# A change to a kernel

A Trainium2 kernel in Tile. Each change is traced through the code before it is run; then its result is given, and at the end why.

## The inputs

From the reference program:

~~~python
D_MODEL = 2048
BATCH = 1
SEQ = 512
DEPTH = 1
DEC_BATCH = 1
DEC_SEQ = 256
PAST_LEN = 128
MIX_WIDTH = D_MODEL
F_WIDTH = MIX_WIDTH // 2
F_GROUPS = 8
F_CH = F_WIDTH // F_GROUPS
A_WIDTH = MIX_WIDTH - F_WIDTH
HEAD_DIM = 64
N_Q_HEADS = A_WIDTH // HEAD_DIM
N_KV_HEADS = 4
GQA_GROUP = N_Q_HEADS // N_KV_HEADS
KV_WIDTH = N_KV_HEADS * HEAD_DIM
IN_WIDTH = F_WIDTH + A_WIDTH + 2 * KV_WIDTH
WINDOW = 128
BLOCK = 128
ROPE_THETA = 10000.0
D_FF = 4 * D_MODEL
EPS = 1e-6
NEG_INF = -1e30
kernel_name = "hymba_fnet_swa_encoder"
_drawn_inputs = setup_inputs
def setup_inputs(seed: int = 0) -> dict:
    key = jax.random.key(seed)
    ks = jax.random.split(key, 16)
    f32 = jnp.float32
    nrm = lambda k, shape, s: jax.random.normal(k, shape, f32) * s
    return {
        'x_prompt': nrm(ks[0], (BATCH, SEQ, D_MODEL), 1.0),
        'x_sample': nrm(ks[1], (DEC_BATCH, DEC_SEQ, D_MODEL), 1.0),
        'ln_mix_g': 1.0 + nrm(ks[2], (DEPTH, D_MODEL), 0.02),
        'w_in': nrm(ks[3], (DEPTH, D_MODEL, IN_WIDTH), D_MODEL ** -0.5),
        'w_fourier': nrm(ks[4], (DEPTH, F_GROUPS, F_CH, F_CH), F_CH ** -0.5),
        'attn_sink': nrm(ks[5], (DEPTH, N_Q_HEADS), 0.5),
        'out_norm_fourier_g': 1.0 + nrm(ks[6], (DEPTH, F_WIDTH), 0.02),
        'out_norm_attn_g': 1.0 + nrm(ks[7], (DEPTH, A_WIDTH), 0.02),
        'w_out': nrm(ks[8], (DEPTH, MIX_WIDTH, D_MODEL), MIX_WIDTH ** -0.5),
        'ln_mlp_g': 1.0 + nrm(ks[9], (DEPTH, D_MODEL), 0.02),
        'w_up': nrm(ks[10], (DEPTH, D_MODEL, D_FF), D_MODEL ** -0.5),
        'w_down': nrm(ks[11], (DEPTH, D_FF, D_MODEL), D_FF ** -0.5),
        'ln_final_g': 1.0 + nrm(ks[12], (D_MODEL,), 0.02),
    }
def setup_inputs(seed=0):
    import zlib
    import numpy as np
    out = dict(_drawn_inputs(seed))
    spreads = {}
    factors = {'attn_sink': 8.0,
     'out_norm_fourier_g': 5.141,
     'out_norm_attn_g': 5.351,
     'ln_mlp_g': 3.671,
     'ln_final_g': 2.914}
    for name, (base, spread) in spreads.items():
        noise = np.random.default_rng([zlib.crc32(name.encode()), seed]).standard_normal(out[name].shape)
        drawn = base * np.exp(spread * noise) if base else spread * noise
        out[name] = __import__('jax').numpy.asarray(drawn.astype(out[name].dtype))
    for name, factor in factors.items():
        out[name] = (out[name] * factor).astype(out[name].dtype)
    return out
~~~

## The kernel

This version passes the check below. Parts that the changes do not touch are left out, as marked.

~~~python
import heapq
import math
from contextlib import ExitStack
import numpy as np
import concourse.bass as bass
import concourse.tile as tile
from concourse import mybir
from concourse._compat import with_exitstack
F32 = mybir.dt.float32
F32R = mybir.dt.float32r
BF16 = mybir.dt.bfloat16
AF = mybir.ActivationFunctionType
ALU = mybir.AluOpType
AX = mybir.AxisListType
PSUM = bass.MemoryType.PSUM
DRAM = bass.MemoryType.DRAM
P = 128
D = 2048
SEQ = 512
DSEQ = 256
T = SEQ + DSEQ
NM = T // P
NK = D // P
DFF = 8192
NFF = DFF // P
FG = 8
NH = 16
NKV = 4
HD = 64
IN_W = 2560
EPS = 1e-6
HALF = T // 2
NEG = -1e30
@with_exitstack
def hybrid_encoder(ctx: ExitStack, tc: tile.TileContext, a: dict):
    nc = tc.nc
    ctx.enter_context(tc.manual_schedule(engines={mybir.EngineType.PE}))
    def f32(ap):
        return ap.bitcast(F32)
    cpool = ctx.enter_context(tc.tile_pool(name="cpool", bufs=1))
    wpool = ctx.enter_context(tc.tile_pool(name="wpool", bufs=1))
    dpool = ctx.enter_context(tc.tile_pool(name="dpool", bufs=1, space=DRAM))
    ident = cpool.tile([P, P], F32, tag="ident", name="ident")
    ones = cpool.tile([P, P], F32, tag="ones", name="ones")
    nc.vector.memset(ones[:], 1.0)
    mhalf = cpool.tile([P, 8], F32, tag="mhalf", name="mhalf")
    nc.vector.memset(mhalf[:], -0.5)
    def edge(pool):
        pool.tile([P, 56], F32, tag="edge", name="edge")
    def stat(name, w=NM):
        return cpool.tile([P, w], F32, tag=name, name=name)
    def split(hi, lo, src, scale=None):
        if scale is None:
            nc.scalar.activation(hi, src, AF.Copy)
            nc.vector.tensor_tensor(out=lo, in0=src, in1=f32(hi), op=ALU.subtract)
        else:
            nc.scalar.activation(hi, src, AF.Copy, scale=scale)
            nc.vector.scalar_tensor_tensor(
                out=lo, in0=src, scalar=scale, in1=f32(hi), op0=ALU.mult, op1=ALU.subtract
            )
    def wload(src, na, nb, pool=wpool, bufs=2):
        raw = pool.tile([P, na, nb], F32, tag="raw", name="raw", bufs=bufs)
        nc.sync.dma_start(raw[:], src)
        return raw
    def wsplit(raw, g=None):
        hi = wpool.tile(raw.shape, F32R, tag="wh", name="wh", bufs=4)
        lo = wpool.tile(raw.shape, F32R, tag="wl", name="wl", bufs=4)
        if g is None:
            split(hi[:], lo[:], raw[:])
        else:
            for i in range(raw.shape[1]):
                split(hi[:, i, :], lo[:, i, :], raw[:, i, :], g(i))
        return hi, lo
    def wpiece(src, na, nb, g=None):
        return wsplit(wload(src, na, nb), g)
    def rsqrt_of(out, ss, n, w, engine=nc.vector):
        engine.tensor_scalar(
            out=out, in0=ss, scalar1=1.0 / n, scalar2=EPS, op0=ALU.mult, op1=ALU.add
        )
        nc.gpsimd.tensor_tensor(out=out, in0=out, in1=mhalf[:, :w], op=ALU.pow)
    def x_rows(m):
        return a["x_prompt"][m * P : (m + 1) * P, :] if m < 4 else a["x_sample"][(m - 4) * P : (m - 3) * P, :]
    def out_rows(m):
        return a["y_prompt"][m * P : (m + 1) * P, :] if m < 4 else a["y_sample"][(m - 4) * P : (m - 3) * P, :]
# ... lines 85 to 88 left out
    zf_d = [dpool.tile([P, T], F32, tag=f"zf{i}", name=f"zf{i}") for i in range(FG)]
    zk_d = [dpool.tile([P, T], F32, tag=f"zk{i}", name=f"zk{i}") for i in range(2)]
    zq_d = [dpool.tile([2 * P, T], F32, tag=f"zq{i}", name=f"zq{i}") for i in range(NKV)]
    qr_d = [[dpool.tile([2 * P, T], F32, tag=f"q{c}{i}", name=f"q{c}{i}") for c in "hl"] for i in range(NKV - 1)]
    of_d = dpool.tile([FG * P, T], F32, tag="of", name="ofd")
    oa_d = [dpool.tile([NH * HD, P], F32, tag=f"oa{i}", name=f"oad{i}") for i in range(NM)]
    y1_d = [[dpool.tile([P, 512], F32, tag=f"y1_{m}_{n}", name=f"y1_{m}_{n}") for n in range(4)] for m in range(NM)]
    x1_d = [[dpool.tile([P, 512], F32, tag=f"x1_{m}_{n}", name=f"x1_{m}_{n}") for n in range(4)] for m in range(NM)]
    w1_d = {x: [[dpool.tile([P, 4, 256], F32, tag=f"{x}{g}{e}", name=f"{x}{g}{e}") for e in range(2)] for g in range(2)] for x in ("s1", "s2")}
    b11_d = [dpool.tile([P, 8, HALF], F32, tag=f"b11{o}", name=f"b11{o}") for o in "hl"]
    s_d = [[dpool.tile([P, 2, HALF], F32, tag=f"s{i}_{j}", name=f"sd{i}_{j}") for j in range(NFF // 4)] for i in range(7)]
    gall = cpool.tile([P, 3 * NK], F32, tag="gall", name="gall")
# ... lines 101 to 103 left out
    def transpose4(ps, src):
        for i in range(4):
            nc.tensor.transpose(ps[:, i * P : (i + 1) * P], src[:, i * P : (i + 1) * P], ident[:])
    def scale_rows(tmp_pool, ps, g, bufs=None):
        tmp = tmp_pool.tile([P, 4, P], F32, tag="tmp", name="tmp", bufs=bufs)
        gb = g.rearrange("p (k o) -> p k o", o=1).to_broadcast([P, 4, P])
        nc.vector.tensor_tensor(out=tmp[:], in0=ps[:].rearrange("p (k t) -> p k t", k=4), in1=gb, op=ALU.mult)
        return tmp
    def transpose_scale_split(ps, tmp_pool, src, g, hi, lo, bufs=None):
        transpose4(ps, src)
        split(hi, lo, scale_rows(tmp_pool, ps, g, bufs)[:])
    out_w = {o: [] for o in ((half, n) for half in range(2) for n in range(4))}
    out_seq = [(half, n, j) for half, n in out_w for j in range(4)]
    raws = {}
    def out_load(i):
        half, n, j = out_seq[i]
        k0 = half * 8 + 2 * j
        src = w_out[:, k0 : k0 + 2, n * 512 : (n + 1) * 512]
        if 4 <= i < 20 and j >= 2:
            raws[i] = ap_.tile([P, FG, P], F32, tag="ofr", name="raw", bufs=2)[:].rearrange("p (a b) t -> p a (b t)", a=2)
            nc.sync.dma_start(raws[i], src)
        else:
            raws[i] = wload(src, 2, 512)
    def out_split(i, more=True):
        half, n, j = out_seq[i]
        k0 = half * 8 + 2 * j
        out_w[half, n].append(wsplit(raws.pop(i), (lambda r: gcat[:, k0 + r : k0 + r + 1]) if half else None))
        if i >= 4:
            i += 4 if i + 4 < 20 or i < 18 else 2 if i >= 20 else len(out_seq)
        else:
            i += 2 if more else len(out_seq)
        if i < len(out_seq):
            out_load(i)
    of_raw = {}
    def load_of(m, tiles=None):
        of_raw[m] = tiles or [
            op.tile([P, FG, P], F32, tag=f"of{'hl'[m - 1]}-1", name="ofr")
            if m < 3 else ap_.tile([P, FG, P], F32, tag="ofr", name="ofr", bufs=2)
        ]
        for i, raw in enumerate(of_raw[m]):
            k = raw.shape[1]
            src = of_d[i * k * P : (i + 1) * k * P, m * P : (m + 1) * P]
            nc.sync.dma_start(raw[:], src.rearrange("(k p) t -> p k t", p=P))
    vctx = ExitStack()
    vp = vctx.enter_context(tc.tile_pool(name="vp", bufs=1, side="right", reuse_waits="tile"))
    vhl = vp.tile([P, NM, NKV, 2, HD], F32R, tag="vhl", name="vhl")
    edge(vp)
    kctx = ExitStack()
    with ExitStack() as ph:
        hp = ph.enter_context(tc.tile_pool(name="hp", bufs=1, reuse_waits="tile"))
        pp = ph.enter_context(tc.tile_pool(name="pp1", bufs=6, space=PSUM))
        xr = [[hp.tile([P, 8, HALF], F32, tag=f"xr{k}{t}", name=f"xr{k}{t}") for t in range(2)] for k in range(2)]
        xs = [hp.tile([P, 2, 8, HALF], F32R, tag=f"xs{i}", name=f"xs{i}") for i in range(2)]
        rb = hp.tile([P, T], F32, tag="rb", name="rb")
# ... lines 158 to 163 left out
        def load7(n):
# ... lines 165 to 168 left out
            for i, x in enumerate(terms7.get(s, (s,))[:2]):
                if n < 2 or i > 0:
                    raw = wpool.tile([P, 4, 256], F32, tag="raw", name="raw", bufs=2)
                else:
                    raw = hq["p"].tile([P, 4, 256], F32, tag="wr", name="wr", bufs=5)
# ... lines 174 to 180 left out
        def sum7(n):
            if n >= NP7:
                return
            s, g, e = names7[n // 4], n // 2 % 2, n % 2
            if s in terms7:
                x, y = raw7[n]
                nc.vector.tensor_tensor(out=x[:], in0=x[:], in1=y[:], op=terms7[s][2])
                if s in w1_d:
                    nc.gpsimd.dma_start(w1_d[s][g][e][:], x[:])
        def high7(n):
            if n >= NP7:
                return
            x = raw7[n][0]
            wh = wpool.tile([P, 4, 256], F32R, tag="wh", name="wh", bufs=4)
            nc.scalar.activation(wh[:], x[:], AF.Copy)
            w7[n] = wh
        def low7(n):
            if n >= NP7:
                return
            x, wh = raw7.pop(n)[0], w7[n]
            wl = wpool.tile([P, 4, 256], F32R, tag="wl", name="wl", bufs=4)
            nc.vector.tensor_tensor(out=wl[:], in0=x[:], in1=f32(wh[:]), op=ALU.subtract)
            w7[n] = (wh, wl)
        def product7(n):
# ... lines 205 to 208 left out
            if e == 0 and opens:
                for r in range(2):
                    tag, bufs = ("f", 2) if bank == "Y" and g == 1 else ("ps", 6)
                    ps7[bank, g, r] = pp.tile([P, 512], F32, tag=tag, name="p7", bufs=bufs)
# ... lines 213 to 221 left out
        def out7(n):
# ... lines 223 to 228 left out
            for r in range(2):
# ... lines 230 to 233 left out
                else:
                    z = hq["p"].tile([P, HALF], F32, tag=f"z{c}{t}", name="z7", bufs=2 if how else 4)
# ... lines 236 to 241 left out
        def part(x, e):
            return x if x.shape[1] == 4 else x[:, 4 * e : 4 * e + 4]
        def xsum(out, x, y, e):
            nc.vector.tensor_tensor(out=part(out, e), in0=part(x, e), in1=part(y, e), op=ALU.subtract)
        def xhigh(hi, x, e):
            nc.scalar.activation(part(hi, e), part(x, e), AF.Copy)
        def xlow(lo, x, hi, e):
            nc.vector.tensor_tensor(out=part(lo, e), in0=part(x, e), in1=f32(part(hi, e)), op=ALU.subtract)
        (b11, b12), (b21, b22) = [[x[:] for x in row] for row in xr]
        (h0, l0), (h1, l1) = [[x[:, o] for o in range(2)] for x in xs]
        fx = {}
        def place(x, k, t):
            fx[x] = hp.tile([P, 8, HALF], F32R, tag=f"xr{k}{t}", name=f"xf{k}{t}")[:]
        def difference(e):
            fx["d"] = hq["p"].tile([P, 4, HALF], F32, tag="d7", name="d7")[:]
            xsum(fx["d"], b22, b12, e)
        def second_block():
            place("h12", 0, 0)
            place("l12", 1, 1)
        def first_block():
            place("h11", 0, 1)
            place("l11", 1, 0)
            for x, d in (("h11", 0), ("l11", 1)):
                nc.sync.dma_start(f32(fx[x]), b11_d[d][:])
        high_at, low_at = {}, {}
        def step(at, n, fn):
            at.setdefault(n, []).append(fn)
# ... lines 269 to 290 left out
        with tc.tile_pool(name="xp", bufs=2, reuse_waits="tile") as xp:
            wv = [xp.tile([P, 4, 256], F32, tag="raw", name="raw", bufs=4) for _ in range(4)]
            places = xs[1][:].rearrange("p o k t -> p (o k t)").rearrange("p (r o i t) -> p r o i t", r=6, o=2, i=4)
            places = [places[:, i] for i in range(6)]
            places += [xp.tile([P, 2, 4, P], F32R, tag="vt", name="vt", bufs=2)[:] for _ in range(2)]
            xhl = {}
            def load_x(m):
                xt = xp.tile([P, D], F32, tag="xt", name=f"xt{m}", bufs=3)
                if m < 2:
                    for q in range(4):
                        qs = slice(q * 512, (q + 1) * 512)
                        nc.sync.dma_start(xt[:, qs], x_rows(m)[:, qs])
                else:
                    nc.sync.dma_start(xt[:], x_rows(m))
                return xt
            def row_norm(m, xt):
                nc.scalar.activation(xt[:], xt[:], AF.Square, accum_out=ss0[:, m : m + 1])
                rsqrt_of(r0[:, m : m + 1], ss0[:, m : m + 1], D, 1, nc.gpsimd)
            def v_proj(m, between=None):
                pv = pp.tile([P, 512], F32, tag="ps", name="pv")
# ... lines 311 to 324 left out
                pg = pv[:, :256].rearrange("p (g d) -> p g d", g=NKV)
                return lambda: split(vhl[:, m, :, 0, :], vhl[:, m, :, 1, :], pg, r0[:, m : m + 1])
            def row_scale(m):
                dg = xp.tile([P, P], F32, tag="dg", name="dg", bufs=1)
                nc.gpsimd.tensor_scalar(
                    out=dg[:], in0=ident[:], scalar1=r0[:, m : m + 1], scalar2=1.0, op0=ALU.mult, op1=ALU.mult
                )
                pb = pp.tile([P, 512], F32, tag="f", name="pb", bufs=2)
                nc.tensor.matmul(pb[:, :P], ones[:], dg[:], start=True, stop=True)
                nc.scalar.copy(rb[:, m * P : (m + 1) * P], pb[:, :P])
            def load_wv(j):
                nc.sync.dma_start(wv[j][:], w_in[:, 4 * j : 4 * j + 4, IN_W - 256 :])
            gt = xp.tile([2 * 32, P], F32, tag="gt", name="gt", bufs=1)
            def load_gains(r, *names, queue=nc.sync):
                for x in names:
                    n = a[x].shape[0] // P
                    queue.dma_start(gt[r : r + n, :], a[x].rearrange("(k p) -> k p", p=P))
                    r += n
            def gains(r, n, c0):
                pg = pp.tile([P, 512], F32, tag="f", name="pg", bufs=2)
                nc.tensor.transpose(pg[:, :n], gt[r : r + n, :], ident[r : r + n, r : r + n])
                nc.vector.tensor_scalar(out=gall[:, c0 : c0 + n], in0=pg[:, :n], scalar1=1.0, scalar2=None, op0=ALU.mult)
# ... lines 347 to 354 left out
            def four(m):
                pts = [pp.tile([P, 512], F32, tag="ps", name="pt") for _ in range(4)]
                for j in range(4):
                    transpose4(pts[j], xts[m][:, j * 512 : (j + 1) * 512])
                    if m == 0 and j == 0:
                        gains(0, NK, 0)
                return pts
            def evacuate(m, pts, js, between=lambda: None):
# ... lines 363 to 378 left out
                for j in js:
                    hi, lo, raw = made[j]
                    nc.scalar.activation(hi, raw, AF.Copy)
                for j in js:
                    hi, lo, raw = made[j]
                    nc.vector.tensor_tensor(out=lo, in0=raw, in1=f32(hi), op=ALU.subtract)
            def split_wv(j):
                wv[j] = wsplit(wv[j])
            def idle(n):
                pw = pp.tile([P, 512], F32, tag="f", name="pw", bufs=2)
                for i in range(n):
                    nc.tensor.matmul(pw[:, :P], ones[:], ones[:], start=True, stop=True)
# ... lines 391 to 430 left out
        with tc.tile_pool(name="hq", bufs=1, reuse_waits="tile") as hq["p"], tc.manual_schedule(
# ... lines 432 to 450 left out
        zp = ph.enter_context(tc.tile_pool(name="zp", bufs=2, reuse_waits="tile"))
        fctx = ExitStack()
        fp = fctx.enter_context(tc.tile_pool(name="fp", bufs=1, reuse_waits="tile"))
        cc = fp.tile([P, 2, P], F32, tag="cc", name="cc")
        nc.sync.dma_start(cc[:], a["c_chan"])
        tabh = fp.tile([P, 4, 256], F32R, tag="tabh", name="tabh")
        tabl = fp.tile([P, 4, 256], F32R, tag="tabl", name="tabl")
        for i in range(2):
            tab = fp.tile([P, 2, 256], F32, tag="zf", name="tab", bufs=2)
            nc.sync.dma_start(tab[:], a["c_pos"][:, 2 * i : 2 * i + 2, :])
            split(tabh[:, 2 * i : 2 * i + 2, :], tabl[:, 2 * i : 2 * i + 2, :], tab[:])
        ssf = fp.tile([P, T], F32, tag="ssf", name="ssf")
        fst = {}
        def load_group(g):
            wf = fp.tile([P, P], F32, tag="wf", name="wf", bufs=2)
            nc.sync.dma_start(wf[:], a["w_fourier"][g])
            z = fp.tile([P, T], F32, tag="zf", name="zf", bufs=2)
            nc.sync.dma_start(z[:], zf_d[g][:])
            fst[g] = (z, wf)
        def fold(g):
            z, wf = fst.pop(g)
            nc.vector.tensor_tensor(out=z[:], in0=z[:], in1=rb[:], op=ALU.mult)
            pc = pp.tile([P, 512], F32, tag="f", name="pc", bufs=2)
            cw = fp.tile([P, 2, 2, P], F32R, tag="cw", name="cw", bufs=2)
            for i in range(2):
                nc.tensor.matmul(pc[:, i * P : (i + 1) * P], cc[:, i, :], wf[:], start=True, stop=True)
            split(cw[:, 0], cw[:, 1], pc[:, :256].rearrange("p (s d) -> p s d", s=2))
            e = fp.tile([P, 320], F32, tag="fe", name="fe")
            o = fp.tile([P, 256], F32, tag="fo", name="fo")
            s = fp.tile([P, 6, P], F32, tag="fs", name="fs")
# ... lines 481 to 495 left out
            sh = fp.tile([P, 6, P], F32R, tag="sh", name="sh")
            sl = fp.tile([P, 6, P], F32R, tag="sl", name="sl")
            split(sh[:], sl[:], s[:])
            ah = fp.tile([P, 6, P], F32R, tag="ah", name="ah")
            al = fp.tile([P, 6, P], F32R, tag="al", name="al")
            fst[g] = (sh, sl, cw, ah, al)
        def stage1(g, b):
            sh, sl, cw, ah, al = fst[g]
            pa = pp.tile([P, 512], F32, tag="f", name="pa", bufs=2)
            if b == 0:
# ... lines 506 to 509 left out
                t = fp.tile([P, 2, P], F32, tag="ft", name="ft")
                nc.scalar.copy(t[:], v[:, :, 1, :])
                nc.vector.tensor_tensor(out=t[:], in0=v[:, :, 0, :], in1=t[:], op=ALU.add)
                split(ah[:, 0:2, :], al[:, 0:2, :], t[:])
                return
            for q in range(2):
# ... lines 516 to 523 left out
            v = bass.AP(v.tensor, v.offset, [v.ap[0], [step, 2], [1, P]])
            split(ah[:, 2 * b : 2 * b + 2, :], al[:, 2 * b : 2 * b + 2, :], v)
            if b == 1:
                split(ah[0:1, 2, :], al[0:1, 2, :], pa[0:1, 0:128])
            elif b == 2:
                split(ah[0:1, 5, :], al[0:1, 5, :], pa[0:1, 256:384])
        def stage2(g):
            ah, al = fst.pop(g)[3:]
            pe = pp.tile([P, 512], F32, tag="f", name="pe", bufs=2)
            pz = pp.tile([P, 512], F32, tag="f", name="pz2", bufs=2)
# ... lines 534 to 537 left out
            of = fp.tile([P, T], F32, tag="of", name="of")
# ... lines 539 to 544 left out
            else:
                sq = fp.tile([P, T], F32, tag="zf", name="sq", bufs=2)
# ... lines 547 to 550 left out
        def fourier_norm():
            ps_r = pp.tile([P, 512], F32, tag="f", name="ps_r", bufs=2)
            for m in range(NM):
                nc.tensor.matmul(ps_r[:, m : m + 1], ssf[:, m * P : (m + 1) * P], ones[:, 0:1], start=True, stop=True)
            rsqrt_of(r1[:], ps_r[:, :NM], FG * P, NM)
            fctx.close()
        kt = {}
        def open_attention():
            kp = kt["kp"] = kctx.enter_context(tc.tile_pool(name="kp", bufs=1, side="right", reuse_waits="tile"))
            for name, shape, src in (
                ("mask", [P, 384], a["c_mask"]), ("cosr", [P, T], a["c_cos"]), ("sinr", [P, T], a["c_sin"]),
                ("sink", [P, 64], a["attn_sink"].partition_broadcast(P)),
            ):
                kt[name] = kp.tile(shape, F32, tag=name, name=name)
                nc.sync.dma_start(kt[name][:, : src.shape[1]], src)
            kt["kdh"] = kp.tile([P, NKV, T], F32R, tag="kdh", name="kdh")
            kt["kdl"] = kp.tile([P, NKV, T], F32R, tag="kdl", name="kdl")
        def rotate(x, y, t0, engine=nc.gpsimd):
            shape = x.shape
            cb, sb = (
                kt[c][: shape[0], t0].rearrange("p (o t) -> p o t", o=1).to_broadcast(shape) for c in ("cosr", "sinr")
            )
            engine.tensor_tensor(out=y, in0=y, in1=sb, op=ALU.mult)
            nc.vector.tensor_tensor(out=x, in0=x, in1=cb, op=ALU.mult)
            nc.vector.tensor_tensor(out=x, in0=x, in1=y, op=ALU.add)
        def rows2(src, s):
            t0 = slice(s * HALF, (s + 1) * HALF)
            x, y = (kt["kp"].tile([P, 1, 512], F32, tag=c, name=c, bufs=n)[:, :, :HALF] for c, n in (("rx", 2), ("ry", 2)))
            z = src[:, t0].rearrange("p (o t) -> p o t", o=1)
            nc.sync.dma_start(x, z)
            for r in range(0, P, 64):
                nc.sync.dma_start(y[r : r + 32], z[r + 32 : r + 64])
                nc.sync.dma_start(y[r + 32 : r + 64], z[r : r + 32])
            rotate(x, y, t0)
            return x[:, 0, :], t0
        def keys(i, s):
            x, t0 = rows2(zk_d[i], s)
            kdh, kdl = kt["kdh"], kt["kdl"]
            for r in range(2):
                g, rs = 2 * i + r, slice(r * HD, (r + 1) * HD)
                for h in (slice(0, 64), slice(64, 128)):
                    nc.scalar.activation(kdh[h, g, t0], x[rs], AF.Copy)
                for h in (slice(0, 64), slice(64, 128)):
                    nc.vector.tensor_tensor(out=kdl[h, g, t0], in0=x[rs], in1=f32(kdh[rs, g, t0]), op=ALU.subtract)
        def queries(g, i, s):
            rs = slice(i * P, (i + 1) * P)
            x, t0 = rows2(zq_d[g][rs], s)
            hi = kt["kp"].tile([P, HALF], F32R, tag="rh", name="rh", bufs=2)
            split(hi[:], x, x, HD ** -0.5)
            nc.scalar.dma_start(qr_d[g][0][rs, t0], f32(hi[:]))
            nc.scalar.dma_start(qr_d[g][1][rs, t0], x)
        units = [(b, g) for b in range(NM) for g in range(NKV)]
        state = {}
        def load_q(u):
            b, g = units[u]
            t0 = slice(b * P, (b + 1) * P)
            rows = lambda src: src[:, t0].rearrange("(h d) t -> d h t", d=HD)
            x = kt["kp"].tile([P, 4, P], F32, tag="rx", name="rx", bufs=2)
            state[u] = {"x": x}
            if g < NKV - 1:
                nc.sync.dma_start(x[0:64], rows(qr_d[g][0]))
                nc.sync.dma_start(x[64:128], rows(qr_d[g][1]))
                return
            y = kt["kp"].tile([P, 4, P], F32, tag="ry", name="ry", bufs=2)
            nc.sync.dma_start(x[0:64], rows(zq_d[g]))
            nc.sync.dma_start(y[0:32], rows(zq_d[g])[32:64])
            nc.sync.dma_start(y[32:64], rows(zq_d[g])[0:32])
            state[u]["y"] = y
        def rotate_q(u):
            b, g = units[u]
            if g == NKV - 1:
                rotate(state[u]["x"][:HD], state[u].pop("y")[:HD], slice(b * P, (b + 1) * P), nc.vector)
        def split_q(u):
            x = state[u].pop("x")
            qs = state[u]["qs"] = kt["kp"].tile([P, 4, P], F32R, tag="qs", name="qs", bufs=2)
            if units[u][1] < NKV - 1:
                nc.scalar.activation(qs[:], x[:], AF.Copy)
                return
            nc.scalar.activation(qs[0:64], x[0:64], AF.Copy, scale=HD ** -0.5)
            nc.vector.scalar_tensor_tensor(
                out=qs[64:128], in0=x[0:64], scalar=HD ** -0.5, in1=f32(qs[0:64]), op0=ALU.mult, op1=ALU.subtract
            )
        todo = {}
        def after(piece, fn):
            todo.setdefault(piece, []).append(fn)
        for g in range(FG):
            p0 = 1 + g
            after(p0 - 1, lambda g=g: load_group(g))
            after(p0, lambda g=g: fold(g))
            for b in range(3):
                after(p0 + 1 + b // 2 * 0.5, lambda g=g, b=b: stage1(g, b))
            after(p0 + 2, lambda g=g: stage2(g))
        after(10.5, fourier_norm)
        after(11, open_attention)
        jobs = [lambda i=i, s=s: keys(i, s) for i in range(2) for s in range(2)]
        jobs += [lambda g=g, i=i, s=s: queries(g, i, s) for g in range(NKV - 1) for i in range(2) for s in range(2)]
        for i, fn in enumerate(jobs):
            after(11 + 0.5 * i, fn)
        for u in range(2):
            after(17 + u, lambda u=u: (load_q(u), split_q(u)))
        after(18.5, lambda: load_of(0, [kt["kp"].tile([P, 4, P], F32, tag="ry", name="ofr", bufs=2) for _ in range(2)]))
# ... lines 652 to 656 left out
        def piece_load(p):
            if p < n_in:
                j, c0 = p % 4, cols[p // 4]
                in_raw[p] = wload(w_in[:, 4 * j : 4 * j + 4, c0 : c0 + 256], 4, 256)
            elif p < n_in + 2:
                out_load(p - n_in)
        def piece_split(p):
            if p < n_in:
                in_w[p] = wsplit(in_raw.pop(p))
                piece_load(p + 2)
            else:
                out_split(p - n_in, p - n_in < 2)
# ... lines 669 to 673 left out
        for piece in range(n_in):
# ... lines 675 to 677 left out
            if j == 0:
                ps = [[pp.tile([P, 512], F32, tag="ps", name="pz") for _ in range(2)] for _ in range(2)]
            piece_split(piece + 1)
            wh, wl = in_w.pop(piece)
            for c in range(2):
# ... lines 683 to 696 left out
                if j == 3:
                    zs = zp.tile([P, T], F32, tag="zs", name="zs")
# ... lines 699 to 709 left out
    op = out_ctx.enter_context(tc.tile_pool(name="op", bufs=1, reuse_waits="tile"))
    att = ExitStack()
    ap_ = att.enter_context(tc.tile_pool(name="att", bufs=2, reuse_waits="tile"))
    pp3 = att.enter_context(tc.tile_pool(name="pp3", bufs=1, space=PSUM, reuse_waits="tile"))
    mask, sink, kdh, kdl = (kt[c] for c in ("mask", "sink", "kdh", "kdl"))
    def key_blocks(b):
        lo, hi = (0, 3) if b < 4 else (4, 5)
        return max(lo, b - 1), min(hi, b + 1)
    def qk(u, heads):
        b, g = units[u]
        k0, k1 = key_blocks(b)
        nk = (k1 - k0 + 1) * P
        st = state[u]
        for h in heads:
            s = tiles.pop("s", None) or pp3.tile([P, 512], F32, tag="s", name="s", bufs=3)
            st[f"s{h}"] = s
            for n, kd in enumerate((kdl, kdh)):
                nc.tensor.matmul(s[:, :nk], st["qs"][:, h, :], kd[:, g, k0 * P : k0 * P + nk], start=(n == 0), stop=(n == 1))
    def row_max(u, heads):
        b, g = units[u]
# ... lines 730 to 733 left out
        if heads[0] == 0:
            for x, w in (("mx", 4), ("nm", 4), ("rs", 4), ("es", 4), ("p", 4 * 384)):
                st[x] = ap_.tile([P, w], F32, tag=x, name=x)
# ... lines 737 to 748 left out
    def exps(u, heads):
        b, g = units[u]
        k0, k1 = key_blocks(b)
        nk = (k1 - k0 + 1) * P
        st = state[u]
        for h in heads:
            nc.scalar.activation(
                st["p"][:, h, :nk], st["p"][:, h, :nk], AF.Exp, bias=st["nm"][:, h : h + 1],
                accum_out=st["rs"][:, h : h + 1],
            )
        if heads[-1] == 3:
            nc.scalar.activation(st["es"][:], st["es"][:], AF.Exp)
    def normalize(u):
        k0, k1 = key_blocks(units[u][0])
        nk = (k1 - k0 + 1) * P
        st = state[u]
        rs, es, p = st["rs"], st["es"], st["p"]
        nc.vector.tensor_tensor(out=rs[:], in0=rs[:], in1=es[:], op=ALU.add)
        nc.vector.reciprocal(out=rs[:], in_=rs[:])
        for h in range(4):
            nc.gpsimd.tensor_scalar(
                out=p[:, h, :nk], in0=p[:, h, :nk], scalar1=rs[:, h : h + 1], scalar2=1.0, op0=ALU.mult, op1=ALU.mult
            )
        st["pt"] = {}
    def trans(u, kb):
# ... lines 774 to 777 left out
        pt = tiles.pop("t", None) or pp3.tile([P, 512], F32, tag="t", name="t", bufs=3)
        for h in range(4):
            nc.tensor.transpose(pt[:, h * P : (h + 1) * P], st["p"][:, h, kb * P : (kb + 1) * P], ident[:])
        th = ap_.tile([P, 512], F32R, tag="th", name="th", bufs=4)
        tl = ap_.tile([P, 512], F32R, tag="tl", name="tl", bufs=4)
# ... lines 783 to 785 left out
    def pv(u, kb):
# ... lines 787 to 791 left out
        if kb == 0:
            st["o"] = pp3.tile([P, 512], F32, tag="t", name="o", bufs=3)
# ... lines 794 to 801 left out
        if last:
            os = ap_.tile([HD, 4 * P], F32, tag="os", name="os", bufs=2)
            def copy():
                nc.scalar.copy(os[:], o[HD:, :])
                later(t_os, finish)
            def finish():
                nc.vector.tensor_tensor(out=os[:], in0=o[:HD, :], in1=os[:], op=ALU.add)
                later(t_put, put)
            def put():
                nc.scalar.dma_start(
                    oa_d[b][g * 256 : (g + 1) * 256, :].rearrange("(h d) t -> d h t", d=HD),
                    os[:].rearrange("p (h t) -> p h t", h=4),
                )
# ... lines 815 to 817 left out
    def oa_tiles(m):
        oa[m] = [
            op.tile([P, 8, P], F32R, tag=f"of{c}{m - 1}", name=f"oa{c}{m}") for c in "hl"
        ] + [op.tile([P, P], F32, tag=f"sr{m}", name="sr")]
    def load_oa(m, when=lambda dt, fn: fn(), spare=None):
        oa_tiles(m)
        oh, ol, sr = oa[m]
        if spare is None:
            raws = [op.tile([P, 4, P], F32, tag="oar", name="oar", bufs=2)[:] for _ in range(2)]
        else:
            raws = spare
        for i, raw in enumerate(raws):
            nc.sync.dma_start(raw, oa_d[m][i * 512 : (i + 1) * 512, :].rearrange("(k p) t -> p k t", p=P))
        def parts_of(i):
            split(oh[:, 4 * i : 4 * i + 4, :], ol[:, 4 * i : 4 * i + 4, :], raws[i])
        def squares():
            for raw in raws:
                nc.scalar.activation(raw, raw, AF.Square)
            nc.gpsimd.tensor_tensor(out=raws[1], in0=raws[1], in1=raws[0], op=ALU.add)
        def reduce():
            nc.vector.tensor_reduce(out=sr[:], in_=raws[1].rearrange("p k t -> p t k"), op=ALU.add, axis=AX.X)
# ... lines 839 to 847 left out
    def at(t, fn):
        clock[1] += 1
        heapq.heappush(events, (t, clock[1], fn))
    def later(dt, fn):
        at(clock[0] + dt, fn)
    def run_events(t):
        while events and events[0][0] <= t:
            clock[0], _, fn = heapq.heappop(events)
            fn()
    for u in range(len(units)):
# ... lines 858 to 864 left out
        if u + 2 < len(units):
            at(t - 3, lambda u=u: load_q(u + 2))
            at(t - 3 + t_rot, lambda u=u: rotate_q(u + 2))
            at(t - 3 + t_split, lambda u=u: split_q(u + 2))
        for kb in range(3):
            at(t + t_trans + d_trans * kb, lambda u=u, kb=kb: trans(u, kb))
# ... lines 871 to 874 left out
    def split_of(m):
        for i, raw in enumerate(of_raw[m]):
            w = raw.shape[1]
            hi, lo = (ofs[m][o][:, w * i : w * i + w, :] for o in range(2))
            split(hi, lo, raw[:])
        if m == 3:
            load_of(5)
    def proj_slot(outs, pieces, step=lambda k: None, late=0):
        for k in range(8):
            wh, wl = pieces[k // 2]
            for ps, lh, ll in outs:
                for n, (l, w) in enumerate(((lh, wh), (lh, wl), (ll, wh))):
                    if n == 2 and k < late:
                        continue
                    nc.tensor.matmul(ps, l(k), w[:, k % 2, :], start=(k == 0 and n == 0), stop=(k == 7 and n == 2))
                for kk in range(late if k == late - 1 else 0):
                    nc.tensor.matmul(ps, ll(kk), pieces[kk // 2][0][:, kk % 2, :], start=False, stop=False)
            step(k)
    load_of(1)
    ofs = [[op.tile([P, FG, P], F32R, tag=f"of{c}{m}", name=f"of{c}{m}") for c in "hl"] for m in range(NM)]
# ... lines 895 to 897 left out
        at(t, lambda i=i: out_load(i))
# ... lines 899 to 905 left out
    with tc.manual_schedule(engines={mybir.EngineType.SP, mybir.EngineType.Activation, mybir.EngineType.DVE, mybir.EngineType.Pool}):
        tiles = {"s": pp3.tile([P, 512], F32, tag="s", name="s", bufs=3), "t": pp3.tile([P, 512], F32, tag="t", name="t", bufs=3)}
        run_events(-0.5)
        for n in range(4):
            for m in range(NM):
                ps = pp3.tile([P, 512], F32, tag="mm", name="pm", bufs=2)
# ... lines 912 to 916 left out
                xc = ap_.tile([P, 512], F32, tag="xc", name="xc", bufs=2)
# ... lines 918 to 924 left out
    tp = tctx.enter_context(tc.tile_pool(name="tp", bufs=1, side="right", reuse_waits="tile"))
    xf = tp.tile([P, 7, 2, 4, HALF], F32R, tag="xf", name="xf")
    edge(tp)
    xq_d = dpool.tile([P, 4, 4, HALF], F32, tag="xq", name="xq")
    x2_d = [dpool.tile([P, 2, 4, HALF], F32, tag=f"x2_{i}", name=f"x2_{i}") for i in range(7)]
    bctx = ExitStack()
    bp = bctx.enter_context(tc.tile_pool(name="bp", bufs=1, side="right", reuse_waits="tile"))
    def x1_transpose(pt, n, mp, yp):
        for s in range(2):
            transpose4(pt[:, s, :], yp[:, s, :])
    def x1_factors(pt, n, mp, when=lambda dt, fn: fn()):
        cx = bp.tile([P, 8, 2, P], F32, tag="cx", name="cx", bufs=2)
# ... lines 937 to 949 left out
        for i, (f, c, w) in enumerate(((0, 0, 2), (2, 3, 5))):
            hi, lo = (xf[:, f : f + w, o, k0 : k0 + 2, ts] for o in range(2))
            when(u_hi * i, lambda hi=hi, c=c, w=w: nc.scalar.activation(hi, cx[:, c : c + w], AF.Copy))
            when(
                u_hi * i + u_lo, lambda hi=hi, lo=lo, c=c, w=w: nc.vector.tensor_tensor(
                    out=lo, in0=cx[:, c : c + w], in1=f32(hi), op=ALU.subtract
                )
            )
    NG = DFF // 512
    steps = (("a11", 0, "X"), ("a12", 1, "Z"), ("s2", 5, "X"), ("s1", 3, "Y"), ("s3", 4, "X"), ("s4", 2, "Y"), ("a22", 6, "X"))
    first_of = {"X": 0, "Z": 1, "Y": 3}
    a21_d = [dpool.tile([P, 2, HALF], F32, tag=f"a21_{g}", name=f"a21_{g}") for g in range(NG)]
    p_d = [[dpool.tile([P, 2, HALF], F32, tag=f"p{q}_{g}", name=f"pd{q}_{g}") for g in range(NG)] for q in range(4)]
# ... lines 963 to 965 left out
    def up_load(u, name):
        if u >= len(units):
            return
        kh, g = units[u]
        c, par = int(name[1]) - 1, int(name[2]) - 1
        pool, tag, bufs = (wpool, "raw", 2) if c == 0 else (up, "ur", 4)
        raw = pool.tile([P, 4, 256], F32, tag=tag, name="ur", bufs=bufs)
        c0 = g * 512 + c * 256
        nc.sync.dma_start(raw[:], w_up[:, 8 * kh + par : 8 * kh + 8 : 2, c0 : c0 + 256])
        uw[u, name] = raw
    def up_sum(u, s):
        name = steps[s][0]
        op_ = lambda out, x, y, op: nc.vector.tensor_tensor(out=uw[u, out][:], in0=uw[u, x][:], in1=uw[u, y][:], op=op)
        if s == 1:
            uw[u, "s1"] = up.tile([P, 4, 256], F32, tag="sx", name="sx", bufs=2)
            op_("s1", "a21", "a22", ALU.add)
        elif s == 2:
            uw[u, "s2"] = up.tile([P, 4, 256], F32, tag="sx", name="sx", bufs=2)
# ... lines 984 to 990 left out
    def up_high(u, s):
        raw = uw[u, steps[s][0]]
        wh = wpool.tile([P, 4, 256], F32R, tag="wh", name="wh", bufs=4)
        nc.scalar.activation(wh[:], raw[:], AF.Copy)
        ux[u, s] = (raw, wh)
    def up_low(u, s):
        raw, wh = ux[u, s]
        wl = wpool.tile([P, 4, 256], F32R, tag="wl", name="wl", bufs=4)
        nc.vector.tensor_tensor(out=wl[:], in0=raw[:], in1=f32(wh[:]), op=ALU.subtract)
        ux[u, s] = (wh, wl)
    def up_product(u, s):
        kh, g = units[u]
        _, f, bank = steps[s]
        if s == first_of[bank]:
            ups[u, bank] = pp.tile([P, 2, 512], F32, tag="ps", name="pu")
# ... lines 1006 to 1017 left out
    def up_tile(u, q, load=False):
        o = uo[u, q] = up.tile([P, 2, HALF], F32, tag="o", name="o", bufs=8)
        if load:
            nc.gpsimd.dma_start(o[:], p_d[q][units[u][1]][:])
        return o
    def up_take(u, q, bank, how):
        src = ups[u, bank][:, :, :HALF]
        if how == "copy":
            nc.scalar.activation(up_tile(u, q)[:], src, AF.Copy)
        else:
            o = uo[u, q][:]
            nc.vector.tensor_tensor(out=o, in0=src, in1=o, op=ALU.add)
    def up_put(u, q):
        nc.scalar.dma_start(p_d[q][units[u][1]][:], uo.pop((u, q))[:])
    def up_relu2(u, q, dst):
        o = uo[u, q][:]
        nc.scalar.activation(o, o, AF.Relu)
        nc.scalar.activation(o, o, AF.Square)
        if dst:
            nc.scalar.dma_start(dst[units[u][1]][:], o)
    def up_left(u, i, x, y, op):
        sm = uo[u, {6: C22, 4: C11}[i]] if u == len(units) - 1 and i in (4, 6) else up.tile([P, 2, HALF], F32, tag="sm", name="sm", bufs=3)
        nc.vector.tensor_tensor(out=sm[:], in0=uo[u, x][:], in1=uo[u, y][:], op=op)
        (nc.gpsimd if u == len(units) - 1 else nc.scalar).dma_start(s_d[i][units[u][1]][:], sm[:])
    def up_out(u, s):
        if units[u][0] == 0:
            q, bank, how = ((C11, "X", "copy"), (C11, "Z", "add"), (C12, "X", "copy"), (C22, "Y", "copy"), (C22, "X", "add"), (C12, "Y", "add"), (C21, "X", "copy"))[s]
            up_take(u, q, bank, how)
            if s in (1, 4, 5, 6) and u < NG - 1:
                up_put(u, q)
            return
        q, bank = ((C11, "X"), (C11, "Z"), (C12, "X"), (C22, "Y"), (C22, "X"), (C12, "Y"), (C21, "X"))[s]
        up_take(u, q, bank, "add")
        if s in (1, 4, 5, 6):
            up_relu2(u, q, {C11: s_d[2], C22: s_d[3], C12: a21_d}.get(q))
    def up_after(u, s):
        if u < 0 or units[u][0] == 0:
            return
        if s == 0:
            up_left(u, 0, C11, C22, ALU.add)
        elif s == 3:
            up_left(u, 5, C12, C11, ALU.subtract)
        elif s == 4:
            up_left(u, 6, C21, C22, ALU.subtract)
            up_left(u, 4, C11, C21, ALU.add)
            for q in range(4):
                del uo[u, q]
    def up_step(u, s):
        q = 7 * u + s
        at = lambda d: divmod(q + d, 7)
# ... lines 1068 to 1086 left out
        if i in (0, 1):
            if (i, o) == (0, 0):
                right.append(up_ctx.enter_context(tc.tile_pool(name="xs", bufs=2, side="right", reuse_waits="tile")))
            if o == 0:
                right[1].append(right[2].tile([P, 2, 4, HALF], F32R, tag="xs", name="xs"))
# ... lines 1092 to 1099 left out
    def x2_load(i):
        for c in range(2):
            xq[i, c] = up.tile([P, 2, HALF], F32, tag="o", name="xq", bufs=8)
            nc.gpsimd.dma_start(xq[i, c][:], xq_d[:, 2 * c : 2 * c + 2, i, :])
    def x2_sums(i):
        ta, tb = (up.tile([P, 2, HALF], F32, tag="o", name="xt", bufs=8) for _ in range(2))
        qa, qb = xq.pop((i, 0)), xq.pop((i, 1))
        sub = lambda out, x, y: nc.vector.tensor_tensor(out=out, in0=x, in1=y, op=ALU.subtract)
        sub(ta[:, 0], qb[:, 0], qa[:, 0])
        sub(ta[:, 1], qb[:, 1], qb[:, 0])
        sub(tb[:, 0], qb[:, 1], ta[:, 0])
        sub(tb[:, 1], qa[:, 1], tb[:, 0])
        xq[i] = [((0, 1), qa[:]), ((2,), qb[:, 1:2]), ((3, 4), ta[:]), ((5, 6), tb[:])]
    def x2_split(i):
        fs, src = xq[i].pop(0)
        hi, lo = (up.tile([P, 2, HALF], F32R, tag="sm", name="xhl", bufs=3) for _ in range(2))
        split(hi[:, : len(fs)], lo[:, : len(fs)], src)
        for j, f in enumerate(fs):
            for o, x in enumerate((hi, lo)):
                nc.gpsimd.dma_start(x2_d[f][:, o, i, :], f32(x[:, j]))
    x2_jobs = {}
# ... lines 1121 to 1127 left out
    with tc.tile_pool(name="pp4", bufs=1, space=PSUM, reuse_waits="tile") as pq, tc.manual_schedule(
        engines={mybir.EngineType.Activation, mybir.EngineType.DVE, mybir.EngineType.Pool, mybir.EngineType.SP}
    ):
        yps = {}
        def turn_loads(half):
            n, mp = divmod(half, 3)
            if half:
                yp = op.tile([P, 2, 512], F32, tag=f"of{'hl'[half % 2]}5", name="yp")[:]
# ... lines 1136 to 1139 left out
            for s, m in enumerate((mp, mp + 3)):
                nc.sync.dma_start(yp[:, s, :], y1_d[m][n][:])
                pool, tag, bufs = ((bp, "xr", 1), (op, "oar", 2))[s]
                xr = pool.tile([P, 4, P], F32, tag=tag, name="xr", bufs=bufs)
                nc.sync.dma_start(xr[:].rearrange("p k t -> p (k t)"), x_rows(m)[:, n * 512 : (n + 1) * 512])
                xrs.append(xr)
            def add():
                for s, xr in enumerate(xrs):
                    nc.gpsimd.tensor_tensor(
                        out=yp[:, s, :], in0=yp[:, s, :], in1=xr[:].rearrange("p k t -> p (k t)"), op=ALU.add
                    )
            at(max(8 * half + u_xr, clock[0]), add)
        def row_factors(mp):
            pr = pq.tile([P, 512], F32, tag="pr", name="pr", bufs=2)
            for m in (mp, mp + 3):
                nc.tensor.matmul(pr[:, m : m + 1], oa[m][2][:], ones[:, 0:1], start=True, stop=True)
            for m in (mp, mp + 3):
                rsqrt_of(r2[:, m : m + 1], pr[:, m : m + 1], NH * HD, 1)
        def x1_rows(n, mp, yp, outs):
            t = 24 * n + 8 * mp + 8
            rows = list(zip((mp, mp + 3), outs))
            def sums():
                for s, (m, ps) in enumerate(rows):
                    nc.vector.scalar_tensor_tensor(
                        out=yp[:, s, :], in0=ps, scalar=r2[:, m : m + 1], in1=yp[:, s, :], op0=ALU.mult, op1=ALU.add
                    )
            def squares():
                for s, (m, ps) in enumerate(rows):
                    nc.scalar.activation(ps, yp[:, s, :], AF.Square, accum_out=ssx[:, m * 4 + n : m * 4 + n + 1])
                    nc.scalar.dma_start(x1_d[m][n][:], yp[:, s, :])
            def factors():
                pt = pq.tile([P, 2, 512], F32, tag="pt", name="ptx", bufs=1)
                x1_transpose(pt, n, mp, yp)
                later(u_cx, lambda: x1_factors(pt, n, mp, later))
# ... lines 1174 to 1181 left out
        spare = bp.tile([P, 8, 2, P], F32, tag="cx", name="cx", bufs=2)
# ... lines 1183 to 1194 left out
        for n in range(4):
            pieces = out_w[1, n]
            for mp in range(3):
                outs = []
                half = 3 * n + mp
                pm = pq.tile([P, 2, 512], F32, tag="mm", name="pm", bufs=2)
# ... lines 1201 to 1207 left out
    pp = ctx.enter_context(tc.tile_pool(name="pp5", bufs=4, space=PSUM, reuse_waits="tile"))
    manual = ctx.enter_context(tc.manual_schedule(engines={mybir.EngineType.Activation, mybir.EngineType.DVE}))
    pts = [(pp.tile([P, 2, 512], F32, tag="ps", name="ptx"), n, mp) for n, mp, _ in pending]
# ... lines 1211 to 1216 left out
    up = up_ctx.enter_context(tc.tile_pool(name="up", bufs=1, reuse_waits="tile"))
# ... lines 1218 to 1235 left out
    def down_piece(k, q, h, keep=False):
        kk = k % HP
        apart = kk // 4 == (0 if (q, h) == (1, 1) else 1 if (q, h, keep) == (0, 0, True) else -1)
        if apart and kk % 4 < 2:
            raw = wpool.tile([P, 1024], F32, tag="raw", name="rw", bufs=2)
        elif apart:
            raw = ep["p"].tile([P, 1024], F32, tag="re", name="re", bufs=2)
        else:
            raw = ep["p"].tile([P, 1024], F32, tag="rd", name="rd", bufs=16)
        r0 = (4 * (k // 2) + 2 * q + k % 2) * P
        nc.sync.dma_start(raw[:], a["w_down"][r0 : r0 + P, h * 1024 : (h + 1) * 1024])
        return raw
# ... lines 1248 to 1262 left out
    def square(m, n):
        jk = ep["p"].tile([P, 512], F32, tag="jk", name="jk", bufs=1)
        nc.scalar.activation(jk[:], acc4(m, n), AF.Square, accum_out=ssy[:, m * 4 + n : m * 4 + n + 1])
    def gains(m, n):
        nc.vector.tensor_tensor(
            out=acc4(m, n), in0=acc4(m, n), in1=ep["gf"][:, n * 512 : (n + 1) * 512], op=ALU.mult
        )
    def take(src, r, c0, sign=1):
        w = src.shape[1]
        y = acc[r][c0 // 1024][:, c0 % 1024 : c0 % 1024 + w]
        nc.vector.scalar_tensor_tensor(
            out=y, in0=src, scalar=(rm if sign > 0 else nrm)[:, r : r + 1], in1=y, op0=ALU.mult, op1=ALU.add
        )
    def last_rows(u, ps):
# ... lines 1277 to 1279 left out
        jk = ep["p"].tile([P, 512], F32, tag="jk", name="jk", bufs=1)
# ... lines 1281 to 1285 left out
        pq = pp.tile([P, 2, 512], F32, tag="ps", name="pdq")
# ... lines 1287 to 1314 left out
    def row_factor(m):
        nc.vector.tensor_reduce(out=ry[:, m : m + 1], in_=ssy[:, m * 4 : m * 4 + 4], op=ALU.add, axis=AX.X)
        rsqrt_of(ry[:, m : m + 1], ry[:, m : m + 1], D, 1)
    def put(m, q, gained, queue=nc.sync):
        y = acc4(m, q)
        if gained:
            nc.scalar.activation(y, y, AF.Copy, scale=ry[:, m : m + 1])
        else:
            nc.vector.scalar_tensor_tensor(
                out=y, in0=y, scalar=ry[:, m : m + 1], in1=ep["gf"][:, q * 512 : (q + 1) * 512], op0=ALU.mult, op1=ALU.mult
            )
        queue.dma_start(out_rows(m)[:, q * 512 : (q + 1) * 512], y)
# ... lines 1327 to 1335 left out
    def factor_tile(u, what):
        dt = F32R if what in ("sh", "sl") else F32
        if u == 0:
            return up.tile([P, 2, HALF], dt, tag="o", name="o" + what, bufs=8)
        return ep["p"].tile([P, 2, HALF], dt, tag=what, name=what, bufs=2 if what == "s2" else 3)
    def loads(u):
        kh, i, j = dunits[u]
        g = kh * HP // 2 + j
        srcs = [x[g] for x in left_terms.get(i, (s_d[i],))]
        ss = [factor_tile(u, what) for what, _ in zip(("sr", "s2"), srcs)]
        for x, src in zip(ss, srcs):
            nc.sync.dma_start(x[:], src[:])
        parts[u] = [ss, [right_load(i, kh * HP + 2 * j + q) for q in range(2)]]
    def sums(u):
# ... lines 1350 to 1354 left out
        for t, o in ws:
            if o is not None:
                add(t, o, ALU.subtract if i in (2, 3) else ALU.add)
            wh = wpool.tile([P, 1024], F32R, tag="wh", name="wh", bufs=4)
            wl = wpool.tile([P, 1024], F32R, tag="wl", name="wl", bufs=4)
# ... lines 1360 to 1365 left out
    def lows(u):
        (sh, sl, sr), whl = parts[u]
        for wh, wl, t in whl:
            nc.vector.tensor_tensor(out=wl[:], in0=t[:], in1=f32(wh[:]), op=ALU.subtract)
        nc.vector.tensor_tensor(out=sl[:], in0=sr[:], in1=f32(sh[:]), op=ALU.subtract)
# ... lines 1371 to 1388 left out
    HP = NFF // 4
    kept, parts, ep = {}, {}, {}
    dunits = [(kh, i, j) for kh in range(2) for i in order for j in range(HP // 2)]
    UL = len(units) - 1
# ... lines 1393 to 1406 left out
    ps = [pp.tile([P, 2, 512], F32, tag="ps", name="pd") for _ in range(3)]
# ... lines 1408 to 1416 left out
    epool = ep["p"] = ctx.enter_context(tc.tile_pool(name="ep", bufs=1, reuse_waits="tile"))
    hold = lambda tag, n, dt=F32: epool.tile([P, 2, HALF] if tag != "re" else [P, 1024], dt, tag=tag, name=tag, bufs=n)
    hold("re", 2)
    hold("sr", 3)
    epool.tile([P, 512], F32, tag="jk", name="jk")
    acc = [[None, None] for m in range(NM)]
    for i in range(2 * NM):
# ... lines 1424 to 1426 left out
        acc[i // 2][i % 2] = epool.tile([P, 1024], F32, tag=f"acc{i}", name=f"acc{i}")
    acc4 = lambda m, n: acc[m][n // 2][:, n % 2 * 512 : (n % 2 + 1) * 512]
    ep["gf"] = epool.tile([P, D], F32, tag="gf", name="gf")
# ... lines 1430 to 1433 left out
    for u, (kh, i, j) in enumerate(dunits):
        if j == 0 and u > 0:
            ps = [pp.tile([P, 2, 512], F32, tag="ps", name="pd") for _ in range(3)]
# ... lines 1437 to 1450 left out
        def evacuate(m, ns=None, i=i, ps=ps):
            for r, c, sign in results[i]:
                x, y = acc[3 * r + m][c][:], ps[m]
                if ns is not None:
                    x, y = x[:, ns * 512 : (ns + 1) * 512], y[:, ns * 512 : (ns + 1) * 512]
                sc = rm if sign > 0 else nrm
                nc.vector.scalar_tensor_tensor(
                    out=x, in0=y, scalar=sc[:, 3 * r + m : 3 * r + m + 1], in1=x, op0=ALU.mult, op1=ALU.add
                )
# ... lines 1460 to 1520 left out
_INS = [
# ... lines 1522 to 1524 left out
_OUTS = {"y_prompt": (SEQ, D), "y_sample": (DSEQ, D)}
def kernel(**inputs):
# ... lines 1527 to 1535 left out
    for name, v in given.items():
        v = np.ascontiguousarray(v)
        arrays[f"in_{name}"] = v
        aps[name] = nc.dram_tensor(f"in_{name}", v.shape, mybir.dt.from_np(v.dtype), kind="ExternalInput").ap()
    for name, shape in _OUTS.items():
        aps[name] = nc.dram_tensor(f"out_{name}", shape, F32, kind="ExternalOutput").ap()
# ... lines 1542 to 1547 left out
~~~

## The check

Each version is built for the chip and then run in the instruction-level simulator with its race detector on. The run must end, and the outputs must be finite and agree with the reference within bounds. A version can fail by a data race, a semaphore race, a deadlock, NaN or inf, wrong values, a read of memory that it has not written, or a refusal by the build. The simulator fills memory that was never written with NaN and refuses most reads of bytes that still belong to an earlier tile. Tile gives a tile its slot at its first write; tiles of one tag take their slots in the order in which the code first writes them, while other ready work may be reordered; a deadlock over slots is found when the kernel is built.

## Change 1, to the kernel above

~~~diff
--- before.py
+++ after.py
@@ -595,10 +595,11 @@
         def queries(g, i, s):
             rs = slice(i * P, (i + 1) * P)
             x, t0 = rows2(zq_d[g][rs], s)
-            hi = kt["kp"].tile([P, HALF], F32R, tag="rh", name="rh", bufs=2)
-            split(hi[:], x, x, HD ** -0.5)
-            nc.scalar.dma_start(qr_d[g][0][rs, t0], f32(hi[:]))
-            nc.scalar.dma_start(qr_d[g][1][rs, t0], x)
+            hi = kt["kp"].tile([P, 512], F32R, tag="qs", name="rh", bufs=2)[:, :HALF]
+            lo = kt["kp"].tile([P, HALF], F32, tag="rl", name="rl", bufs=2)
+            split(hi, lo[:], x, HD ** -0.5)
+            nc.scalar.dma_start(qr_d[g][0][rs, t0], f32(hi))
+            nc.scalar.dma_start(qr_d[g][1][rs, t0], lo[:])
         units = [(b, g) for b in range(NM) for g in range(NKV)]
         state = {}
         def load_q(u):
~~~

### Trace

1. The single hunk, in `queries(g, i, s)`: `hi` moves from tag "rh" ([P, 384] F32R, bufs=2) to tag "qs" ([P, 512] F32R, bufs=2, sliced to 384 columns). A new tile `lo` (tag "rl", [P, 384] F32, bufs=2) takes the low part instead of `x`. The two scalar-queue DMAs to `qr_d[g][0]` and `qr_d[g][1]` read `hi` and `lo`. No PSUM bank and no explicit semaphore is touched.

2. Space in pool `kp`. "rh" goes: 2 × 1536 B. "rl" comes: 2 × 1536 B. Tag "qs" already holds `[P, 4, P]` F32R, 2048 B; the new `[P, 512]` F32R is 2048 B too. Net growth is zero.

3. Operands. `hi` is now an access pattern, so `split(hi, ...)` and `f32(hi)` (`ap.bitcast(F32)`) get a pattern of 384 contiguous elements per partition. ScalarE writes `hi` = `x` × 0.125 in SBUF. VectorE computes `out=lo, in0=src, scalar=scale, in1=f32(hi)`; both inputs start at partition 0. `lo` is F32, the dtype `x` had as the output. Each DMA is F32 to F32, so no cast is asked of the scalar queue. All 128 × 384 elements of `hi` and `lo` are written before their DMA; columns 384 to 511 of `hi` are never read.

4. Values. `lo = x*0.125 - hi` as before, only no longer in place. `x` (tag "rx") is now released after the VectorE op rather than after the DMA, which is earlier.

5. Code order on tag "qs". The jobs sit at `after(11 + 0.5 * i, fn)`: i = 0..3 are `keys` (11 to 12.5), i = 4..15 are the twelve `queries` (13 to 18.5). `after(17 + u, ...)` adds `load_q(u), split_q(u)` at 17 and 18, appended behind the job with the same key. The loop that drains `todo` is left out; taking the keys in rising order gives:
 - 13 to 16.5: hi of jobs 4..11; 17: hi12, then `qs` of unit 0;
 - 17.5: hi13; 18: hi14, then `qs` of unit 1;
 - 18.5: hi15, which is `queries(2, 1, 1)`.

6. Slots, two for the tag. hi4 to hi12 each release after their subtract and DMA. `qs0` takes one slot. Its readers are the matmuls in `qk(0, ...)`: `nc.tensor.matmul(s[:, :nk], st["qs"][:, h, :], ...)`, in the attention phase. hi13 and hi14 pass one after the other through the remaining slot. `qs1` then takes it, since hi14 releases after its DMA, and holds it until `qk(1, ...)`. At 18.5 both slots are held, and hi15 needs one.

7. Can `qk(0)` finish before hi15 is written? It needs `qs0`, `kdl`, `kdh` and an "s" tile of `pp3`.
 - `qs0` comes from `load_q(0)`: unit (0, 0), `qr_d[0]`, written by jobs 4..7. No dependence on job 15.
 - `kdh`, `kdl` come from jobs 0..3.
 - PE is in manual order from the start, `tc.manual_schedule(engines={PE})`. Job 15 has no PE instruction. `load_of(0, ...)` at 18.5 uses tag "ry", whose previous tile `y` of job 15 is released by `rotate`, before `hi15`.
 - `pp3` is opened after `ph` closes. `pp1` holds "ps" × 6 and "f" × 2, all 8 banks, so `pp3` reuses them, with `reuse_waits="tile"`. Job 15 touches no PSUM tile and no tile of `hp`, `zp` or `fp`; all its SBUF tiles are in `kp`, which stays open.
 So no data edge leads from hi15 to `qk(0)`.

8. Engine order on ScalarE. hi15's activation is traced outside the later `tc.manual_schedule(engines={SP, Activation, DVE, Pool})` block; the one around `hq` has closed before `zp` opens. Outside these, ready ScalarE work may pass the blocked activation. The evacuations of the last input pieces (`zs`, lines left out) and `piece_split(piece + 1)` feed the PE work ahead of `qk(0)`; their tags are "zs", "wh", "wl", not "qs". They can be scheduled before hi15. Would the attention block's own ScalarE work have to wait behind hi15? Even so, `qk(0)` takes none of its operands from it. Its first "s" tile is `tiles.pop("s")`, the next two take the other slots of bufs=3, and the fourth head needs head 0's tile released by `row_max`, a reader inside the manual block.

9. That fourth head is the open point. `qs0` is released only after head 3's matmuls, which need `row_max(0, ...)` to have read `s0`. The reading lines are left out. If the block orders only its own instructions among themselves, `row_max` runs, `qs0` frees, hi15 writes, and `qs2` follows in tag order. For u = 0, `load_q(2)` is traced at `t - 3` and `split_q(2)` at `t - 3 + t_split`, early in the manual block. `split_q(2)` writes `qs2` on ScalarE, after hi15 in tag order, so after `qs0` is released; it needed that release before the change too. `load_q(2)` writes an "rx" tile. "rx" order: x of job 14, x of unit 1, x15, x of unit 2; unit 1's is free after `qs1`, so it proceeds. `qs2` now needs a second release: hi15's (after `qs0`) or `qs1`'s. hi15's release needs only its subtract on VectorE and its scalar-queue DMA, both unordered by the block. The chain is longer but has no cycle.

10. Reader of job 15's output: `qr_d[2]` rows 128..255, columns 384..767. `load_q(2)` reads columns 0..127 of `qr_d[2]`; at most it waits on hi15's DMAs if tracked per tile. It issues on SP in manual order at `t - 3`. `qk(0)` and `row_max(0)` need no printed later SP load. But `split_q(2)` on ScalarE already waits for `qs0`, so the passing order places unit 0's `s0` release ahead of it.

11. Weighing. Space, operands and values close in steps 2 to 4. The riskiest access is hi15's write into tag "qs" while `qs0` and `qs1` hold both slots. It closes through `qk`'s last matmul on `st["qs"]`, which has no printed dependence on job 15. A slot deadlock remains the main alternative, should a pool boundary or the manual block order unit 0's work behind hi15. The forecast is a pass.

Verdict before the run: it passes the check (chance of passing: 57 in 100).

### Result

The version deadlocked.

~~~text
DeadlockException: Deadlock detected!
Tile rh_4119 (needed by I-4121, InstActivation from kernel.py::57) is waiting for a slot of tag 'qs' of pool 'kp' (bufs=2); all of that tag's slots are held by qs_3986, qs_4077.
Tile raw_4133 (needed by I-4134, InstDMACopy from kernel.py::63) is waiting for a slot of tag 'raw' (without tag= or offset=, a tile's tag is its name) of pool 'wpool' (bufs=2); all of that tag's slots are held by raw_3992, raw_4083.
If the tiles on a line above must be live at the same time, raise bufs= for their tag or give some of them another tag.
  line 1543, in kernel: with tile.TileContext(nc) as tc:
~~~

## Trying a fix

`rh_4119`, written by I-4121 at `hi`'s activation in `split`, waits for tag "qs" of `kp`. Its two slots belong to `qs_3986` and `qs_4077`. Job 15 runs at 18.5, but `split_q(0)` runs at 17 and `split_q(1)` at 18; both tiles live until `qk`. The changed `hi` line put job 15 into their tag, so its write needs attention matmuls first. The second line, `raw_4133` at `wload`'s DMA, waits for `raw_3992` and `raw_4083`; likely their splits stand behind I-4121 on ScalarE, and PE, in manual order, needs them before `qk(0)`. That closes the cycle. The last job must take its slot before the second query tile. Moving unit 1 behind job 15 does that without the space that a third slot or a separate tag needs.

~~~diff
--- before.py
+++ after.py
@@ -649,5 +649,5 @@
             after(11 + 0.5 * i, fn)
         for u in range(2):
-            after(17 + u, lambda u=u: (load_q(u), split_q(u)))
+            after(17 + 1.5 * u, lambda u=u: (load_q(u), split_q(u)))
         after(18.5, lambda: load_of(0, [kt["kp"].tile([P, 4, P], F32, tag="ry", name="ofr", bufs=2) for _ in range(2)]))
         dst = [zk_d[i][:] for i in range(2)]
~~~

Unit 0 keeps key 17 and one "qs" slot. Jobs 13, 14 and 15 pass through the other, each released by its subtract and DMA, and unit 1 takes it last at 18.5. Tag "rx" then runs job 14, job 15, unit 1, unit 2, and each earlier tile frees without attention work. No space is added. The remaining risk is an omitted line that relies on unit 1 at key 18, or a hidden second fault; a pass is likely. Chance of passing: 86 in 100.

The patched version passed the check.

The pass confirms that the order of first writes was at fault: with unit 1 behind job 15, the same two slots suffice. It does not prove the likely engine-order link, which rests on left-out lines, as does whether `raw_4133` holds a piece of `w_in` or of `w_out`, and the patched version was not run on a chip. The patch cures the fault and keeps the whole change. Unit 1's early preparation is given up, and unit 0 still narrows jobs 13 to 15 to one slot; its line could move too.

## Why change 1 failed

The rule that decides the case comes from the check: a tile gets its slot at its first write, and tiles of one tag are first written in code order. A short-lived tile queued behind tiles that fill the tag waits for the last readers of one of them, here matmuls of the attention phase. Before the change `hi` had its own tag "rh", whose tiles all free after a subtract and a DMA, so no `queries` job waited on `qk`.

On a chip. The build stops while the instructions are being ordered, so no program exists and nothing reaches a chip.

The trace in hindsight. Step 6 found the hazard: "At 18.5 both slots are held, and hi15 needs one." Its counts are right.

Step 8 dismissed it: "ready ScalarE work may pass the blocked activation", and the splits "can be scheduled before hi15". That assumed, unchecked, that nothing fixes the order around the piece loop. The `raw` load that the message reports as stuck speaks against it. Step 7's conclusion covers data edges only, and step 9's "no cycle" rests on the same assumption. Step 11 took this over and said that the write "closes through `qk`'s last matmul".

The printed code showed a tile written in one phase waiting on readers in a later phase. Between them stand a reuse of all 8 PSUM banks, PE in manual order, and an "s" tag of three slots for four heads. No printed line guaranteed the overtaking, so deadlock should have ranked first. The patched version needs no overtaking for job 15: its tile gets a slot that another `queries` job frees. The loop that drains `todo` is left out.

To carry over. When a short-lived tile joins a tag that also holds long-lived tiles, list the tag's first writes in code order and find any write that meets all slots held by tiles whose readers are traced later. Treat that as a likely slot deadlock until it is shown that the readers of one of those tiles can run without that write.
